# A change to a kernel

A Trainium2 kernel in raw Bass. Each change is traced through the code before it is run; then its result is given, and at the end why.

## The inputs

From the reference program:

~~~python
D_MODEL = 1024
BATCH = 1
SEQ = 256
DEPTH = 1
HEAD_DIM = 64
SCALE = HEAD_DIM ** -0.5
EPS = 1e-6
NEG = -1e30
DIL_PAIRS = ((128, 1), (512, 4), (2048, 16))
N_DIL_GROUPS = len(DIL_PAIRS)
HEADS_A = 8
WIDTH_A = N_DIL_GROUPS * HEADS_A * HEAD_DIM
OUT_A = HEADS_A * HEAD_DIM
ROT_DIM_A = HEAD_DIM // 4
THETA_PARTIAL = 500000.0
HEADS_B_Q = 8
HEADS_B_KV = 2
WIDTH_B_Q = HEADS_B_Q * HEAD_DIM
WIDTH_B_KV = HEADS_B_KV * HEAD_DIM
OUT_B = WIDTH_B_Q
Q_BLOCK = 128
GRID_W = 64
THETA_AXIAL = 10000.0
N_BRANCHES = 2
IN_COLS = 3 * WIDTH_A + WIDTH_B_Q + 2 * WIDTH_B_KV + N_BRANCHES * D_MODEL
N_EXPERTS = 32
TOP_K = 4
D_FF = 1024
SWIGLU_LIMIT = 7.0
SWIGLU_ALPHA = 1.702
EXPERT_BLOCK = 128
DEPTH_2 = 2
N_MIXERS = 3
GDN_DK = 128
GDN_DV = 128
GDN_HEADS = D_MODEL // GDN_DK
GDN_CONV = 4
GDN_CHUNK = 64
GDN_QK = GDN_HEADS * GDN_DK
GDN_V = GDN_HEADS * GDN_DV
GDN_IN = 2 * GDN_QK + 2 * GDN_V + 2 * GDN_HEADS
MOBA_DH = 128
MOBA_HEADS = D_MODEL // MOBA_DH
MOBA_BLOCK = 256
def setup_inputs(seed=0):
    out = dict(first_inputs(seed))
    for name, value in second_inputs(seed + 1).items():
        if name != "x":
            out[name + "_2"] = value
    return out
def setup_inputs(seed=0):
    import zlib
    import numpy as np
    out = dict(_drawn_inputs(seed))
    spreads = {}
    factors = {'qn_a': 3.053,
     'kn_a': 5.092,
     'qn_b': 3.459,
     'b_gate_up': 4.705,
     'b_down': 5.343,
     'a_norm_g_2': 22.807}
    for name, (base, spread) in spreads.items():
        noise = np.random.default_rng([zlib.crc32(name.encode()), seed]).standard_normal(out[name].shape)
        drawn = base * np.exp(spread * noise) if base else spread * noise
        out[name] = jnp.asarray(drawn.astype(out[name].dtype))
    for name, factor in factors.items():
        out[name] = (out[name] * factor).astype(out[name].dtype)
    return out
~~~

## The kernel

This version passes the check below. Parts that the changes do not touch are left out, as marked.

~~~python
from contextlib import ExitStack
import numpy as np
import concourse.bass as bass
from concourse import mybir
F32 = mybir.dt.float32
F32R = mybir.dt.float32r
I32 = mybir.dt.int32
U32 = mybir.dt.uint32
ALU = mybir.AluOpType
ACT = mybir.ActivationFunctionType
AX = mybir.AxisListType.X
P = 128
S = 256
NT = S // P
D = 1024
# ... lines 16 to 23 left out
MAXBLK = S * TOPK // BLK + NE
# ... lines 25 to 31 left out
def shape_constants():
# ... lines 33 to 37 left out
    pos = np.arange(S, dtype=np.float32)
# ... lines 39 to 43 left out
    cos_a = np.concatenate([c, c, np.ones((S, 48))], 1)
    sin_a = np.concatenate([-s, s], 1)
    cr, sr = angles((np.arange(S) // 64).astype(np.float32), 16, 10000.0)
    cc, sc = angles((np.arange(S) % 64).astype(np.float32), 16, 10000.0)
# ... lines 48 to 59 left out
    q, k = np.arange(S)[:, None], np.arange(S)[None, :]
# ... lines 61 to 92 left out
W_CHUNKS = ([("q_b", 0, 4608, 512), ("kv_b", 0, 5120, 256)] +
# ... lines 94 to 96 left out
            [("gate", j, 5376 + 512 * j, 512) for j in range(4)])
# ... lines 98 to 105 left out
                events.append(("half", c, tile, half))
# ... lines 107 to 154 left out
TURN_GDN = 16
# ... lines 156 to 222 left out
            events.append(("half", c, tile, 0))
# ... lines 224 to 230 left out
            events.append(("half", c, tile, 1))
# ... lines 232 to 246 left out
def program(nc, t, out):
    ctx = ExitStack()
    with ctx:
# ... lines 250 to 254 left out
        late = sb("late", [P, NT * NG * S])
        res = sb("res", [P, NT, D])
        with ExitStack() as low_scope:
            pre_low = low_scope.enter_context(nc.sbuf_tensor("pre_low", [P, KD, S], F32R))
# ... lines 259 to 267 left out
        with ExitStack() as first_scope:
# ... lines 269 to 271 left out
            with ExitStack() as high_scope:
                pre_high = high_scope.enter_context(nc.sbuf_tensor("pre_high", [P, KD, S], F32R))
            actT = sb1("actT", [P, KD, S])
            with ExitStack() as o_scope:
                o_scope.enter_context(nc.sbuf_tensor("ahead_of_o", [P, 3072], F32))
                oT_parts = o_scope.enter_context(nc.sbuf_tensor("oT_parts", [P, 2, 2, 4, S], F32R))
# ... lines 278 to 280 left out
        act_parts = sb("act_parts", [P, 2, KD, S], F32R)
        hid_parts = sb("hid_parts", [P, 2, 22, S], F32R)
        sb("arena_rest", [P, 17920 - 13312])
        ps = ctx.enter_context(nc.psum_tensor("ps", [P, 8, 512], F32))
# ... lines 285 to 310 left out
        qT_a, kT_a = area(0, 12, S), area(3072, 12, S)
        v_a = area(6144, NT, 1536)
        qT_b, kT_b, v_b = area(9216, 4, S), area(10240, S), area(10496, NT, P)
# ... lines 314 to 327 left out
        xT = area(6144, KD, S)
# ... lines 329 to 357 left out
        v_step, a_step, p_step = sem("vector_step"), sem("scalar_step"), sem("pool_step")
# ... lines 359 to 400 left out
        (late_in, ba_in, ln_in, silu_done, gd_logits, gd_soft, gd_g, gd_gc, gd_cols, gd_decay,
         un_turned, un_squared, un_summed, un_scale, un_ready, un_back, un_evac, v_turned, v_scaled,
         gd_pair, gd_diff, gd_e, gd_lt, iv_ct, iv_t1, iv_t1s, iv_y, iv_x, fin_pe, fin_dve, fin_act,
         o_squared, o_summed, o_scale, o_gated, ln_mean, ln_square, ln_scale, ln_done,
# ... lines 405 to 423 left out
        qT, kT = area(0, H2, S), area(2048, H2, S)
        vT = ring[:, 5, 0:H2 * S].rearrange("p (h n) -> p h n", n=S)
        aT = area(4096, 4, 512)
        vb = area(6144, 4, 512)
        k_dec, k_beta = area(8192, 2, 512), area(9216, 2, 512)
        o_gdn = area(8192, NT, D)
# ... lines 430 to 433 left out
        conv = area(10240, 2, S)
# ... lines 435 to 437 left out
        U0, w1T = area(2048, 2, 512), area(3072, 2, 512)
        state, U1 = area(10240, 2, 512), area(11264, 2, 512)
# ... lines 440 to 457 left out
        qT_m, kT_m, v_m = area(2048, H2, S), area(4096, H2, S), area(6144, NT, D)
        o_m = area(8192, NT, D)
        heads_m, swap_m = area(10240, 2, 512), area(11264, P)
        probs_m, probsT_m = area(11392, 2, S), area(11904, S)
# ... lines 462 to 628 left out
        def _(pe):
# ... lines 630 to 666 left out
            def scores(u):
                if u < PAIR_UNITS:
# ... lines 669 to 672 left out
                    for kv in range(2):
                        q = slice(64 * kv, 64 * kv + 64)
                        mm = pe.matmul(ps[:, 4 + kv, 0:S], qT_b[q, pair, tile * P:(tile + 1) * P],
                                       kT_b[q, :], start=True, stop=True)
                else:
# ... lines 678 to 682 left out
                    for g in range(NG):
                        mm = pe.matmul(ps[:, 4 + g // 2, (g % 2) * S:(g % 2 + 1) * S],
# ... lines 685 to 693 left out
            def weighted(u):
                pe.wait_ge(pt_act, u + 1)
                pe.wait_ge(probs_ready, min(u + 2, UNITS))
                if u < PAIR_UNITS:
                    pe.wait_ge(v_ready, 2)
                    for kv in range(2):
                        for kt in range(2):
                            j = 2 * kv + kt
                            mm = pe.matmul(ps[:, 5, S + 64 * kv:S + 64 * kv + 64],
# ... lines 703 to 705 left out
                else:
# ... lines 707 to 711 left out
                    for j in range(6):
                        g, kt = divmod(j, 2)
                        mm = pe.matmul(ps[:, 5, S:S + 64], probsT[:, j * P:(j + 1) * P],
# ... lines 715 to 939 left out
            for kind, n in GDN_TIMELINE:
                if kind == "conv":
# ... lines 942 to 944 left out
                    for k in range(KD):
                        at = P * (n % 4)
                        mm = pe.matmul(ps[:, g % GB, 0:S], raw_place(load, KD, 512)[:, k, at:at + P],
# ... lines 948 to 965 left out
                elif kind == "unit_turn":
# ... lines 967 to 970 left out
                    src = (qT, kT)[which]
# ... lines 972 to 978 left out
                else:
# ... lines 980 to 988 left out
                    elif kind == "pair":
# ... lines 990 to 995 left out
                        for j in range(4):
# ... lines 997 to 1002 left out
                            mm = pe.matmul(ps[:, 7, c], kT[:, h, s], qT[:, h, s], start=True,
                                           stop=True)
                        mm.then_inc(gd_pair, 1)
                    elif kind == "left_turn":
                        pe.wait_ge(iv_x, FIRST_XT[n])
                        if n == 0:
                            pe.wait_ge(v_scaled, 4)
                        else:
                            pe.wait_ge(iv_x, FIRST_X[n - 1])
                        for j, at in eighths:
                            mm = pe.matmul(ps[at, 3, j], XT_64[at, n, j], ident[at, at], start=True,
                                           stop=True)
                        mm.then_inc(iv_y, 1)
            for z in range(2, 4):
                read_out(pe, G_Z + z)
            def left_product(n):
                group, b = n % 4, 4 * (n % 2)
                if n < 20:
                    pe.wait_ge(iv_ct, n + 1)
                pe.wait_ge(iv_x, 8 + n - 3 if n > 3 else FIRST_X[n])
                if n >= 2:
                    pe.wait_ge(iv_t1s, n - 1)
                if n < 20:
                    for j, at in eighths:
                        mm = pe.matmul(ps[at, b, j], level_ct[at, n % 2, j], X_64[at, group, j],
                                       start=True, stop=True)
                else:
                    for j in range(4):
                        c = slice(64 * j, 64 * j + 64)
                        mm = pe.matmul(ps[64:P, b, c], LT[0:64, group, j * P + 64:(j + 1) * P],
                                       X_64[0:64, group, c], start=True, stop=True)
                mm.then_inc(iv_t1, 1)
            def both_products(n):
                group, b = n % 4, 4 * (n % 2)
                pe.wait_ge(iv_t1s, n + 1)
                if n >= 2:
                    pe.wait_ge(iv_x, 8 + n - 1)
                if n < 20:
                    for j, at in eighths:
                        pe.matmul(ps[at, b + 1, j], XT_64[at, group, j], left[at, n % 2, j],
                                  start=True, stop=True)
                    for j, at in eighths:
                        mm = pe.matmul(ps[at, b + 2, j], left[at, n % 2, j], XT_64[at, group, j],
                                       start=True, stop=True)
                else:
                    for j in range(4):
                        c = slice(64 * j, 64 * j + 64)
                        mm = pe.matmul(ps[0:64, b + 2, c], left[64:P, n % 2, c],
                                       XT_64[64:P, group, c], start=True, stop=True)
                mm.then_inc(iv_y, 1)
            for n in range(24 + 2):
                if n < 24:
                    left_product(n)
                if n >= 2:
                    both_products(n - 2)
            def batch(bank, lhs, rhs, wait):
                for s_, v_ in wait:
                    pe.wait_ge(s_, v_)
                for j in range(4):
                    c = slice(j * P, (j + 1) * P)
                    mm = pe.matmul(ps[:, bank, c], lhs(c), rhs(c), start=True, stop=True)
                mm.then_inc(fin_pe, 1)
            for half in range(2):
                batch(half, lambda c: XT[:, half, c], lambda c: vb[:, half, c],
                      [(iv_x, 8 + 24), (iv_ct, 24)])
# ... lines 1068 to 1091 stand in the diff
            def mixer_out(g, load, first, layer, between):
                for tile in range(NT):
                    for n in range(2):
                        at = None
                        if (tile, n) == (0, 1) and between:
                            at = (KD // 2, between)
# ... lines 1098 to 1104 stand in the diff
                    j, tile = divmod(i, 2)
                    read_out(pe, up_product(layer, j, tile))
                    if layer + i:
                        pe.wait_ge(hid_split, 12 * layer + i)
                    for c in range(FFN_CHUNKS[j] // P):
                        mm = pe.transpose(ps[:, 3, c * P:(c + 1) * P],
                                          hidden[:, i % 2, c * P:(c + 1) * P], ident)
                    mm.then_inc(hid_turned, 1)
                g = G_FFN[layer]
                for tile in range(NT):
                    for part_ in range(2):
                        second(g + 2 * tile + part_, tok(tile), LOAD_FFN[layer] + part_, KD, 512,
                               (TURN_LN1[layer], tile),
                               (2, lambda: turn_normed(4 * layer + 1))
                               if (tile, part_) == (0, 1) else None)
                g += 4
                for j, n in list(enumerate(FFN_CHUNKS))[1:]:
                    for part_ in range(2):
                        for tile in range(NT):
                            second(g, tok(tile), LOAD_FFN[layer] + 2 * j + part_, KD, n)
                            g += 1
                            if part_ == 0:
                                turn_hidden(2 * j - 2 + tile)
                def w2_piece(n, piece, tile):
                    k0, k1 = W2_PARTS[piece]
                    load = LOAD_FFN[layer] + 12 + 3 * n + piece
                    i = g + 2 * n + tile
                    if piece == 0:
                        pe.wait_ge(gemm_free[i % GB], i // GB)
                    s_ = slice(tile * P, (tile + 1) * P)
                    kn = k1 - k0
                    for k in range(kn):
                        split_wait(load, k, kn)
                        mm = exact(ps[:, i % GB, :],
                                   (hid_high[:, k0 + k, s_], hid_low[:, k0 + k, s_]),
                                   [part_place(load, a, kn, 512)[:, k, :] for a in range(2)],
                                   start=(k0 + k == 0), stop=(k0 + k == 21))
                    if piece == 2:
                        mm.then_inc(gemm_ready, 1)
                    elif tile:
                        mm.then_inc(w2_used, 1)
                for piece in range(3):
                    if piece == 2:
                        turn_hidden(10)
                        turn_hidden(11)
                    pe.wait_ge(hid_split, 12 * layer + 4 * (piece + 1))
                    for tile in range(NT):
                        w2_piece(0, piece, tile)
                for tile in range(NT):
                    w2_piece(1, 0, tile)
                for tile in range(NT):
                    w2_piece(1, 1, tile)
                    if layer == 0 and tile:
                        pe.wait_ge(ln_done, 3)
                        turn(6, 0, res)
                    w2_piece(1, 2, tile)
            feed_forward(0)
            m = 0
            for event in MOBA_TIMELINE:
                if event[0] == "half":
                    _, c, tile, half = event
                    g = G_MOBA + 2 * c + tile
                    load = LOAD_MOBA + c
# ... lines 1168 to 1224 left out
        def _(act):
# ... lines 1226 to 1235 left out
            for tile in range(NT):
                for b in range(2):
                    s_ = (slice(None), slice(4 * b, 4 * b + 4), slice(tile * P, (tile + 1) * P))
                    act.wait_ge(turn_done, 2 * tile + b + 1)
                    act.activation(pre_high[s_], xT[s_], ACT.Copy).then_inc(act_high_done, 1)
            def cast_quarter(load, q):
# ... lines 1242 to 1253 left out
                act.activation(part_place(load, 0, kn, n)[:, s_, :],
                               slot(raw_slot(load), kn, n)[:, s_, :], ACT.Copy).then_inc(pre_cast, 1)
            m = 0
            e = 0
            for event in TIMELINE:
# ... lines 1259 to 1261 left out
                if event[0] == "half" and event[3] == 1:
# ... lines 1263 to 1270 left out
                    if kind == "kv_b":
                        act.activation(v_b[:, tile, :], ps[:, bank, P:2 * P], ACT.Copy)\
# ... lines 1273 to 1282 left out
                    elif kind == "v_a":
                        act.activation(v_a[:, tile, group * 512:(group + 1) * 512], ps[:, bank, :],
                                       ACT.Copy).then_inc(gemm_free[bank], 1)
# ... lines 1286 to 1293 left out
                elif event[0] == "turn_heads":
# ... lines 1295 to 1304 left out
                    act.activation(dst, src, ACT.Copy).then_inc(heads_evac, 1)
                    e += 1
                elif event[0] == "attend":
                    i = event[1]
                    if 0 <= i - 1 < UNITS:
                        act.wait_ge(probs_turned, i)
                        act.activation(probsT[:, 0:512], ps[:, 6, :], ACT.Copy).then_inc(pt_act, 1)
                    if i < UNITS:
# ... lines 1313 to 1315 left out
                        if i < PAIR_UNITS:
                            for kv in range(2):
                                ins = act.activation(probs[:, kv * S:(kv + 1) * S],
                                                     ps[:, 4 + kv, 0:S], ACT.Exp,
# ... lines 1320 to 1325 left out
            for b in range(2):
                for tile in range(NT):
                    act.wait_ge(o_turned, 2 * b + tile + 1)
                    act.activation(oT_parts[:, 0, b, :, tile * P:(tile + 1) * P],
                                   ps[:, 4 + 2 * b + tile, :].rearrange("p (c s) -> p c s", s=P),
                                   ACT.Copy).then_inc(act_high_done, 1)
# ... lines 1332 to 1351 left out
            for tile in range(NT):
                for b in range(2):
                    act.wait_ge(turned, 4 + 2 * tile + b + 1)
                    act.activation(pre_high[:, 4 * b:4 * b + 4, tile * P:(tile + 1) * P],
                                   ps[:, 4 + 2 * tile + b, :].rearrange("p (k n) -> p k n", n=P),
                                   ACT.Copy).then_inc(act_high_done, 1)
# ... lines 1358 to 1373 left out
            act.activation(gate_sumT.rearrange("p a b -> p (a b)"), ps[:, 3, 0:2 * P], ACT.Copy)\
# ... lines 1375 to 1378 left out
            with act.Fori(0, blocks) as b:
# ... lines 1380 to 1382 left out
                act.activation(weightsT.rearrange("p a b -> p (a b)"), ps[:, 1, 0:2 * P], ACT.Copy)\
                    .then_inc(m_gtsb, 1)
                act.wait_ge(used[5], b + 1)
                act.activation(y_e, ps[:, 3, :], ACT.Copy).then_inc(m_y, 1)
            for tile in range(NT):
                for b in range(2):
                    act.wait_ge(turned, TURN_X2 + 2 * tile + b + 1)
                    act.activation(actT[:, 4 * b:4 * b + 4, tile * P:(tile + 1) * P],
                                   ps[:, 4 + 2 * tile + b, :].rearrange("p (k n) -> p k n", n=P),
                                   ACT.Copy).then_inc(turn_done, 1)
            act.wait_ge(gd_logits, 1)
            step.on(act.activation(beta, ba[:, :, 0:8], ACT.Sigmoid))
            step.on(act.activation(e_alog, a_log, ACT.Exp))
            n = step.on(act.activation(nab[:, :, 0:8], nab[:, :, 0:8], ACT.Exp))
            act.wait_ge(a_step, n)
            act.activation(lsp[:, :, 0:8], nab[:, :, 0:8], ACT.Ln, bias=ones_col).then_inc(gd_soft, 1)
            for kind, n in GDN_TIMELINE:
                if kind == "conv":
                    read_out(act, G_QKV + n)
                    act.activation((qT, kT, vT)[n // 8][:, n % 8, :], conv[:, n % 2, :], ACT.Silu)\
                        .then_inc(silu_done, 1)
                elif kind == "z":
                    g = G_Z + n
                    act.wait_ge(gemm_ready, g + 1)
                    act.activation(z_rows[:, n % 2, (n // 2) * 512:(n // 2) * 512 + 512],
                                   ps[:, g % GB, :], ACT.Silu).then_inc(gemm_free[g % GB], 1)
                elif kind == "sums":
                    act.wait_ge(gd_cols, 1)
                    step.on(act.activation(e_cum, cum, ACT.Exp))
                    act.activation(k_scale, rest, ACT.Exp).then_inc(gd_decay, 1)
                elif kind == "unit_turn":
                    act.wait_ge(un_turned, n + 1)
                    if n:
                        act.wait_ge(un_summed, n)
                    act.activation(unit_sq, ps[:, 4 + n % 2, :], ACT.Square).then_inc(un_squared, 1)
                elif kind == "unit_back":
                    which, half, tile = n // 4, (n // 2) % 2, n % 2
                    act.wait_ge(un_back, n + 1)
                    act.activation((qT, kT)[which][:, 4 * half:4 * half + 4, tile * P:(tile + 1) * P],
                                   ps[:, 6 + n % 2, :].rearrange("p (j n) -> p j n", n=P), ACT.Copy)\
                        .then_inc(un_evac, 1)
                elif kind == "pair":
                    act.wait_ge(gd_diff, n + 1)
                    act.activation(decay[:, n % 2], decay[:, n % 2], ACT.Exp).then_inc(gd_e, 1)
            def cast_part(load, q):
                k, n = LOAD_SHAPES[load]
                if q == 0:
                    act.wait_ge(loaded2[load % len(RAW_SLOTS)], 16 * (load // len(RAW_SLOTS) + 1))
                    if load >= LOAD_GDN_OUT + 2:
                        used_up(act, load - 2)
                w = k // parts_of(load)
                s_ = slice(w * q, w * q + w)
                act.activation(part_place(load, 0, k, n)[:, s_, :], raw_place(load, k, n)[:, s_, :],
                               ACT.Copy).then_inc(pre_cast, 1)
            def cast_load(load):
                for q in range(parts_of(load)):
                    cast_part(load, q)
            def turn_high(first, tile):
                for b in range(2):
                    act.wait_ge(turned, first + 2 * tile + b + 1)
                    act.activation(act_high[:, 4 * b:4 * b + 4, tile * P:(tile + 1) * P],
                                   ps[:, 4 + 2 * tile + b, :].rearrange("p (k n) -> p k n", n=P),
                                   ACT.Copy).then_inc(act_high_done, 1)
            for n in range(24):
                act.wait_ge(iv_t1, n + 1)
                if n >= 2:
                    act.wait_ge(iv_y, 4 + n - 1)
                rows_64 = slice(0 if n < 20 else 64, P)
                act.activation(left[rows_64, n % 2], ps[rows_64, 4 * (n % 2), 0:256], ACT.Copy)\
                    .then_inc(iv_t1s, 1)
                if n in GDN_SPLITS:
                    cast_part(*GDN_SPLITS[n])
            for i, dst in enumerate((U0[:, 0], U0[:, 1], w1T[:, 0], w1T[:, 1])):
                act.wait_ge(fin_pe, i + 1)
# ... lines 1457 to 1469 stand in the diff
            def ln_squares(i):
                act.wait_ge(ln_mean, i + 1)
                if i % 2:
                    act.wait_ge(ln_square, i)
                act.activation(junk, res[:, i % 2, :], ACT.Square, bias=ln_mu[:, i % 2:i % 2 + 1],
                               accum_out=ln_var[:, i % 2:i % 2 + 1]).then_inc(ln_square, 1)
            def ln_load(place, g_name, b_name, layer):
                act.dma_start(ln_rows[place][:, 0, :], everyone(g_name, layer * D, D))\
                    .then_inc(ln_in, 16)
                act.dma_start(ln_rows[place][:, 1, :], everyone(b_name, layer * D, D))\
                    .then_inc(ln_in, 16)
            def feed_forward(layer):
                for i in range(12):
                    j, tile = divmod(i, 2)
                    n = FFN_CHUNKS[j]
                    g = gate_product(layer, j, tile)
                    act.wait_ge(gemm_ready, g + 1)
                    if i == 0:
                        act.wait_ge(ln_square, 4 * layer + 2)
                    if j:
                        read_out(act, up_product(layer, j - 1, tile))
                    act.activation(silu_g[:, tile, 0:n], ps[:, g % GB, 0:n], ACT.Silu)\
                        .then_inc(gemm_free[g % GB], 1)
                    if j:
                        hidden_out(layer, i - 2)
                    if tile:
                        cast_load(LOAD_FFN[layer] + 2 * j + 2)
                        cast_load(LOAD_FFN[layer] + 2 * j + 3)
                cast_load(LOAD_FFN[layer] + 14)
                hidden_out(layer, 10)
                hidden_out(layer, 11)
                for load in range(LOAD_FFN[layer] + 15, LOAD_FFN[layer] + 18):
                    cast_load(load)
            def mixer_norm(layer):
                first = LOAD_FFN[layer]
                ln_squares(4 * layer)
                cast_part(first, 0)
                turn_high(TURN_LN1[layer], 0)
                for q in range(1, 4):
                    cast_part(first, q)
                cast_part(first + 1, 0)
                ln_squares(4 * layer + 1)
                for q in range(1, 4):
                    cast_part(first + 1, q)
                ln_load(1, "ln2_g_2", "ln2_b_2", layer)
                turn_high(TURN_LN1[layer], 1)
            def hidden_out(layer, i):
                j, tile = divmod(i, 2)
                k = FFN_CHUNKS[j] // P
                act.wait_ge(hid_turned, 12 * layer + i + 1)
                act.activation(hid_high[:, 4 * j:4 * j + k, tile * P:(tile + 1) * P],
                               ps[:, 3, 0:k * P].rearrange("p (j n) -> p j n", n=P), ACT.Copy)\
                    .then_inc(hid_evac, 1)
            act.wait_ge(iv_t1, 24)
            ln_load(0, "ln1_g_2", "ln1_b_2", 0)
            turn_high(TURN_GDN, 1)
            mixer_norm(0)
            feed_forward(0)
            ln_squares(2)
            cast_part(LOAD_MOBA, 0)
            turn_high(TURN_MOBA_IN, 0)
            for q in range(1, 4):
# ... lines 1532 to 1536 left out
            for event in MOBA_TIMELINE:
                if event[0] == "half" and event[3]:
# ... lines 1539 to 1542 left out
                    if kind == "v":
                        act.activation(v_m[:, tile, half * 512:(half + 1) * 512], ps[:, g % GB, :],
                                       ACT.Copy).then_inc(gemm_free[g % GB], 1)
                    else:
# ... lines 1547 to 1549 left out
                        act.activation(four_heads(heads_m[:, m % 2]), four_heads(ps[:, g % GB, :]),
                                       ACT.Copy).then_inc(mb_copied, 1)
                        m += 1
                elif event[0] == "turn_heads":
# ... lines 1554 to 1556 left out
                    act.activation((qT_m if kind == "q" else kT_m)
                                   [:, 4 * half:4 * half + 4, tile * P:(tile + 1) * P],
                                   ps[:, 3, :].rearrange("p (j n) -> p j n", n=P), ACT.Copy)\
# ... lines 1560 to 1563 left out
                elif event[0] == "attend":
# ... lines 1565 to 1574 left out
                    if 0 <= i - 1 < MOBA_UNITS:
# ... lines 1576 to 1580 left out
                        act.activation(probsT_m[:, 0:n], ps[:, 6, 0:n], ACT.Copy).then_inc(mb_pt, 1)
# ... lines 1582 to 1588 left out
        def _(dve):
# ... lines 1590 to 1603 left out
            def low_part(load, q):
# ... lines 1605 to 1608 left out
                dve.tensor_tensor(part_place(load, 1, k, n)[:, s_, :],
                                  raw_place(load, k, n)[:, s_, :],
                                  part_place(load, 0, k, n)[:, s_, :], ALU.subtract)\
# ... lines 1612 to 1615 left out
            def turn_low(first, tile):
                for b in range(2):
                    dve.wait_ge(act_high_done, PRE_HIGHS + first - TURN_GDN + 2 * tile + b + 1)
                    s_ = (slice(None), slice(4 * b, 4 * b + 4), slice(tile * P, (tile + 1) * P))
                    dve.tensor_tensor(act_low[s_], ps[:, 4 + 2 * tile + b, :]
                                      .rearrange("p (k n) -> p k n", n=P), act_high[s_],
                                      ALU.subtract).then_inc(turn_done, 1)
# ... lines 1623 to 1630 left out
            def low_quarter(load, q):
# ... lines 1632 to 1634 left out
                dve.tensor_tensor(part_place(load, 1, kn, n)[:, s_, :],
                                  slot(raw_slot(load), kn, n)[:, s_, :],
                                  part_place(load, 0, kn, n)[:, s_, :], ALU.subtract)\
# ... lines 1638 to 1665 left out
            for tile in range(NT):
                for b in range(2):
                    s_ = (slice(None), slice(4 * b, 4 * b + 4), slice(tile * P, (tile + 1) * P))
                    dve.wait_ge(act_high_done, 2 * tile + b + 1)
                    dve.tensor_tensor(pre_low[s_], xT[s_], pre_high[s_], ALU.subtract)\
# ... lines 1671 to 1673 left out
            for event in TIMELINE:
# ... lines 1675 to 1677 left out
                if event[0] == "half" and event[3] == 1:
# ... lines 1679 to 1736 left out
                    elif kind == "gate":
# ... lines 1738 to 1744 left out
                elif event[0] == "attend":
                    i = event[1]
                    u = i - 2
                    if 0 <= u < UNITS:
# ... lines 1749 to 1751 left out
                        if u < PAIR_UNITS:
                            pair, tile = divmod(u, 2)
                            dst = o_b[:, tile].rearrange("p (k j e) -> p k j e", k=2, e=HD)[:, :, pair]
                            dve.tensor_tensor(dst, ps[:, 5, S:S + 128]
# ... lines 1756 to 1758 left out
                        else:
                            h, tile = divmod(u - PAIR_UNITS, 2)
                            dve.tensor_scalar(o_a[:, tile, h * HD:(h + 1) * HD], ps[:, 5, S:S + HD],
                                              inv[:, 0:1], None, ALU.mult).then_inc(o_ready, 1)
                    u = i - 1
                    if 0 <= u < UNITS:
                        if u >= PAIR_UNITS:
                            dve.wait_ge(probs_turned, u + 1)
                            dve.tensor_copy(probsT[:, 512:768], ps[:, 7, 0:S]).then_inc(pt_dve, 1)
# ... lines 1768 to 1772 left out
                    if i < UNITS:
                        dve.wait_ge(scores_ready, i + 1)
                        if i < PAIR_UNITS:
                            n = step.on(dve.tensor_reduce(peak, ps[:, 4:6, 0:S], AX, ALU.max))
# ... lines 1777 to 1788 left out
            for b in range(2):
                for tile in range(NT):
                    s_ = slice(tile * P, (tile + 1) * P)
                    dve.wait_ge(act_high_done, 4 + 2 * b + tile + 1)
                    dve.tensor_tensor(oT_parts[:, 1, b, :, s_],
                                      ps[:, 4 + 2 * b + tile, :].rearrange("p (c s) -> p c s", s=P),
                                      oT_parts[:, 0, b, :, s_], ALU.subtract).then_inc(oT_ready, 1)
# ... lines 1796 to 1821 left out
            for tile in range(NT):
                for b in range(2):
                    s_ = (slice(None), slice(4 * b, 4 * b + 4), slice(tile * P, (tile + 1) * P))
                    dve.wait_ge(act_high_done, 8 + 2 * tile + b + 1)
                    dve.tensor_tensor(pre_low[s_], ps[:, 4 + 2 * tile + b, :]
                                      .rearrange("p (k n) -> p k n", n=P), pre_high[s_],
                                      ALU.subtract).then_inc(turn_done, 1)
# ... lines 1829 to 1968 left out
            for q in (1, 3):
                low_rows = slice(NE * q, NE * q + NE)
                ins = dve.tensor_tensor(bias_parts[low_rows], raw_bias[low_rows],
                                        bias_parts[low_rows], ALU.subtract)
# ... lines 1973 to 2029 left out
            four_v = lambda ap: ap.rearrange("p (j n) -> p j n", n=P)
            by_64 = lambda ap: ap.rearrange("p (h n) -> p h n", n=64)
            def pair_decay(group):
# ... lines 2033 to 2035 left out
                for j in range(4):
                    at = 8 * tile + 4 * half + j
                    ins = dve.tensor_scalar(e[:, j * P:(j + 1) * P], ps[:, 4, j * P:(j + 1) * P],
                                            cum[:, at:at + 1], 0.0, ALU.subtract, ALU.min)
# ... lines 2040 to 2043 left out
                c = step.on(dve.tensor_tensor(aT[:, group], ps[:, 7, :], e, ALU.mult))
                d = step.on(dve.tensor_tensor(LT[:, group], ps[:, 6, :], e, ALU.mult))
                after(c)
                step.on(dve.tensor_tensor(four_v(aT[:, group]), four_v(aT[:, group]),
                                          tri[:, None, :].broadcast_to([P, 4, P]), ALU.mult))
                after(d)
                full, by = four_v(LT[:, group]), four_v(ps[:, 5, :])
# ... lines 2051 to 2056 left out
            def first_left(group):
# ... lines 2058 to 2064 left out
                dve.tensor_tensor(x3, ident_64[:, None, :].broadcast_to([P, 4, 64]), x3,
                                  ALU.subtract).then_inc(iv_x, 1)
# ... lines 2067 to 2071 left out
            for kind, n in GDN_TIMELINE:
                if kind == "conv":
                    g = G_QKV + n
                    x, y = ps[:, g % GB, 0:S], conv[:, n % 2, :]
# ... lines 2076 to 2079 left out
                    for back in (1, 2, 3):
                        after(c)
                        ins = dve.scalar_tensor_tensor(y[:, back:], x[:, 0:S - back],
# ... lines 2083 to 2087 left out
                elif kind == "sums":
                    dve.wait_ge(gd_gc, 1)
                    c = step.on(dve.tensor_copy(cum, ps[:, 3, 0:16]))
                    after(c)
                    dve.tensor_tensor(rest, ps[:, 3, 16:24], cum[:, 0:8], ALU.subtract)\
                        .then_inc(gd_cols, 1)
                    dve.wait_ge(gd_decay, 1)
                    c = step.on(dve.tensor_tensor(bg, beta[:, 1, :], e_cum[:, 8:16], ALU.mult))
                    after(c)
                elif kind == "unit_turn":
                    which, half, tile = n // 4, (n // 2) % 2, n % 2
                    r = unit_ss[:, 4 * (n % 2):4 * (n % 2) + 4]
                    dve.wait_ge(un_squared, n + 1)
                    dve.tensor_reduce(r, four_v(unit_sq), AX, ALU.add).then_inc(un_summed, 1)
                    dve.wait_ge(un_scale, n + 1)
                    if n >= 2:
                        dve.wait_ge(un_back, n - 1)
                    dve.scalar_tensor_tensor(four_v(unit[:, n % 2]), four_v(ps[:, 4 + n % 2, :]),
                                             1.0 if which else HD2 ** -0.5,
                                             r[:, :, None].broadcast_to([P, 4, P]), ALU.mult,
                                             ALU.mult).then_inc(un_ready, 1)
                    dve.wait_ge(un_ready, n + 1)
                    if which:
                        by = (k_scale if tile == 0 else bg)[:, 4 * half:4 * half + 4]
                        c = step.on(dve.tensor_tensor(
                            four_v((k_dec if tile == 0 else k_beta)[:, half]), four_v(unit[:, n % 2]),
                            by[:, :, None].broadcast_to([P, 4, P]), ALU.mult))
                elif kind == "v_turn":
                    half, tile = n // 2, n % 2
                    dve.wait_ge(v_turned, n + 1)
                    dve.tensor_tensor(four_v(vb[:, 2 * tile + half]), four_v(ps[:, 3, :]),
                                      beta[:, tile, 4 * half:4 * half + 4, None]
                                      .broadcast_to([P, 4, P]), ALU.mult).then_inc(v_scaled, 1)
                elif kind == "pair":
                    pair_decay(n)
                    if n == 0:
                        dve.wait_ge(late_in, 16)
                    first_left(n)
            copy_left(3)
            for place in range(len(RAW_SLOTS), RING):
                dve.wait_ge(used[expert_chunk_in(place)], blocks)
            for z in range(4):
                read_out(dve, G_Z + z)
            def gained(tile):
                z = z_rows[:, tile, :].rearrange("p (h n) -> p h n", n=P)
                return step.on(dve.tensor_tensor(z, z, o_gain[:, None, :].broadcast_to([P, 8, P]),
                                                 ALU.mult))
            for n in range(24):
                group, b = n % 4, 4 * (n % 2)
                dve.wait_ge(iv_y, 4 + n + 1)
                if n < 20:
                    step.on(dve.tensor_tensor(X_64[:, group], X_64[:, group], ps[:, b + 1, 0:256],
                                              ALU.subtract))
                    dve.tensor_tensor(XT_64[:, group], XT_64[:, group], ps[:, b + 2, 0:256],
                                      ALU.subtract).then_inc(iv_x, 1)
                else:
                    if n == 20:
                        dve.wait_ge(iv_ct, 20)
                    dve.tensor_scalar(four_v(XT[:, group])[0:64, :, 64:P],
                                      by_64(ps[0:64, b + 2, 0:256]), -1.0, None, ALU.mult)\
                        .then_inc(iv_x, 1)
                if n in (1, 3):
                    z_gained = gained(n // 2)
# ... lines 2151 to 2167 stand in the diff
                halves = []
                for half in range(2):
                    src = ps[:, half, :] if tile == 0 else row_half(o_gdn, 1, half)
                    if tile == 0:
                        dve.wait_ge(o_squared, half + 1)
                    halves.append(step.on(dve.tensor_tensor(
                        row_half(o_gated_rows, tile, half), src, row_half(z_rows, tile, half),
                        ALU.mult)))
                return halves[1]
            def head_sums(tile):
                dve.wait_ge(o_squared, 2 * tile + 2)
                dve.tensor_reduce(o_ss[:, 8 * tile:8 * tile + 8],
                                  junk_o.rearrange("p (h n) -> p h n", n=P), AX, ALU.add)\
                    .then_inc(o_summed, 1)
            def scaled_heads(tile, gated):
                dve.wait_ge(o_scale, tile + 1)
                after(gated)
# ... lines 2185 to 2205 stand in the diff
            turn_low(TURN_GDN, 1)
            def ln_add(tile, n, g):
                dve.wait_ge(gemm_ready, g + 1)
                part_ = res[:, tile, n * 512:(n + 1) * 512]
                dve.scalar_tensor_tensor(part_, part_, ALPHA, ps[:, g % GB, :], ALU.mult, ALU.add,
                                         accum_out=ln_sum[:, 2 * tile + n:2 * tile + n + 1])\
                    .then_inc(gemm_free[g % GB], 1)
            def norm_sum(i, products):
                tile = i % 2
                for g in products:
                    read_out(dve, g)
                mu = ln_mu[:, tile:tile + 1]
                c = step.on(dve.tensor_tensor(mu, ln_sum[:, 2 * tile:2 * tile + 1],
                                              ln_sum[:, 2 * tile + 1:2 * tile + 2], ALU.add))
                after(c)
                dve.tensor_scalar(mu, mu, -1.0 / D, None, ALU.mult).then_inc(ln_mean, 1)
                dve.wait_ge(ln_mean, i + 1)
            def norm_rows(i, place):
                tile = i % 2
                x = res[:, tile, :]
                dve.wait_ge(ln_in, 32 * (i // 2 + 1))
                if i:
                    dve.wait_ge(ln_done, i)
                c = step.on(dve.scalar_tensor_tensor(ln_gained, x, ln_mu[:, tile:tile + 1],
                                                     ln_rows[place][:, 0, :], ALU.add, ALU.mult))
                dve.wait_ge(ln_scale, i + 1)
                after(c)
                dve.scalar_tensor_tensor(x, ln_gained, ln_var[:, tile:tile + 1],
                                         ln_rows[place][:, 1, :], ALU.mult, ALU.add)\
                    .then_inc(ln_done, 1)
            def mixer_norm(layer, g):
                first = LOAD_FFN[layer]
                for n in range(2):
                    ln_add(0, n, g + n)
                norm_sum(4 * layer, (g, g + 1))
                norm_rows(4 * layer, 0)
                ln_add(1, 0, g + 2)
                low_part(first, 0)
                turn_low(TURN_LN1[layer], 0)
                low_part(first, 1)
                low_part(first, 2)
                ln_add(1, 1, g + 3)
                norm_sum(4 * layer + 1, (g + 2, g + 3))
                low_part(first, 3)
                low_part(first + 1, 0)
                norm_rows(4 * layer + 1, 0)
                for q in range(1, 4):
                    low_part(first + 1, q)
                turn_low(TURN_LN1[layer], 1)
            def feed_forward(layer, next_load):
                first = LOAD_FFN[layer]
                def hidden_split(i):
                    j, tile = divmod(i, 2)
                    k = FFN_CHUNKS[j] // P
                    s_ = (slice(None), slice(4 * j, 4 * j + k), slice(tile * P, (tile + 1) * P))
                    dve.wait_ge(hid_evac, 12 * layer + i + 1)
                    dve.tensor_tensor(hid_low[s_], ps[:, 3, 0:k * P]
                                      .rearrange("p (j n) -> p j n", n=P), hid_high[s_],
                                      ALU.subtract).then_inc(hid_split, 1)
                def gated_hidden(j, tile):
                    n = FFN_CHUNKS[j]
                    i = 2 * j + tile
                    u = up_product(layer, j, tile)
# ... lines 2269 to 2300 left out
                if next_load:
                    low_part(next_load, 0)
                    turn_low(TURN_MOBA_IN, 0)
# ... lines 2304 to 2310 left out
                if next_load:
                    turn_low(TURN_MOBA_IN, 1)
# ... lines 2313 to 2315 left out
            for event in MOBA_TIMELINE:
                if event[0] == "half" and event[3]:
# ... lines 2318 to 2326 left out
                    x3, y3 = four_v(ps[:, g % GB, :]), four_v(heads_m[:, m % 2])
# ... lines 2328 to 2376 left out
            for tile in range(NT):
                turn_low(TURN_MOBA_OUT, tile)
# ... lines 2379 to 2394 left out
def kernel(**inputs):
# ... lines 2396 to 2408 left out
    out = nc.dram_tensor("out_0_dram", (1, S, D), _mybir.dt.float32, kind="ExternalOutput").ap()
# ... lines 2410 to 2412 left out
~~~

## The check

Each version is built for the chip and then run in the instruction-level simulator with its race detector on. The run must end, and the outputs must be finite and agree with the reference within bounds. A version can fail by a data race, a semaphore race, a deadlock, NaN or inf, wrong values, a read of memory that it has not written, or a refusal by the build. The simulator fills memory that was never written with NaN and refuses most reads of bytes that still belong to an earlier tile.

## Change 1, to the kernel above

~~~diff
--- before.py
+++ after.py
@@ -1068,24 +1068,27 @@
             for half in range(2):
                 batch(2 + half, lambda c: k_beta[:, half, c], lambda c: XT[:, 2 + half, c], [])
             for half in range(2):
+                batch(half, lambda c: aT[:, half, c], lambda c: U0[:, half, c],
+                      [(fin_act, half + 1)])
+            for half in range(2):
                 batch(4 + half, lambda c: XT[:, 2 + half, c], lambda c: vb[:, 2 + half, c], [])
             for half in range(2):
-                batch(6 + half, lambda c: k_dec[:, half, c], lambda c: U0[:, half, c],
-                      [(fin_act, half + 1)])
-            for half in range(2):
-                batch(half, lambda c: aT[:, half, c], lambda c: U0[:, half, c], [])
+                batch(6 + half, lambda c: k_dec[:, half, c], lambda c: U0[:, half, c], [])
             for half in range(2):
                 batch(2 + half, lambda c: w1T[:, half, c], lambda c: state[:, half, c],
-                      [(fin_act, 2 + half + 1), (fin_dve, 3 + half)])
+                      [(fin_act, 2 + half + 1), (fin_dve, half + 1)])
             for half in range(2):
-                batch(4 + half, lambda c: qT[:, 4 * half + c.start // P, P:S],
-                      lambda c: state[:, half, c], [(fin_dve, half + 1)])
-            for half in range(2):
-                batch(6 + half, lambda c: aT[:, 2 + half, c], lambda c: U1[:, half, c],
-                      [(fin_dve, 4 + half + 1)])
+                batch(half, lambda c: qT[:, 4 * half + c.start // P, P:S],
+                      lambda c: state[:, half, c], [(o_squared, half + 1)])
             def turn_gated(tile):
                 pe.wait_ge(o_gated, tile + 1)
                 turn(4, tile, o_gated_rows)
+            pe.wait_ge(fin_act, 6)
+            turn_gated(0)
+            for half in range(2):
+                batch(6 + half, lambda c: aT[:, 2 + half, c], lambda c: U1[:, half, c],
+                      [(fin_dve, 2 + half + 1)])
+            pe.wait_ge(fin_dve, 6)
             def turn_normed(i):
                 pe.wait_ge(ln_done, i + 1)
                 turn(5, i % 2, res)
@@ -1098,7 +1101,6 @@
                         if (tile, n) == (1, 1):
                             at = (2, lambda: turn_normed(4 * layer))
                         second(g + 2 * tile + n, tok(tile), load + n, KD, 512, (first, tile), at)
-            turn_gated(0)
             mixer_out(G_GDN_OUT, LOAD_GDN_OUT, TURN_GDN, 0, lambda: turn_gated(1))
             def feed_forward(layer):
                 def turn_hidden(i):
@@ -1457,13 +1459,16 @@
                 act.wait_ge(iv_y, 4 + 24)
                 act.activation(dst, ps[:, i, :], ACT.Copy).then_inc(fin_act, 1)
             for half in range(2):
-                act.wait_ge(fin_pe, 9 + half)
+                act.wait_ge(fin_pe, 5 + half)
                 act.activation(junk_o[:, half * 512:(half + 1) * 512], ps[:, half, :], ACT.Square)\
                     .then_inc(o_squared, 1)
+            for half in range(2):
+                act.wait_ge(fin_pe, 7 + half)
+                act.activation(U1[:, half], ps[:, 4 + half, :], ACT.Copy).then_inc(fin_act, 1)
             turn_high(TURN_GDN, 0)
             act.wait_ge(o_summed, 1)
             for half in range(2):
-                act.wait_ge(fin_dve, 9 + half)
+                act.wait_ge(fin_dve, 7 + half)
                 act.activation(junk_o[:, half * 512:(half + 1) * 512],
                                o_gdn[:, 1, half * 512:(half + 1) * 512], ACT.Square)\
                     .then_inc(o_squared, 1)
@@ -2151,17 +2156,6 @@
                 if n in GDN_SPLITS:
                     low_part(*GDN_SPLITS[n])
             dve.wait_ge(iv_y, 4 + 24)
-            for half in range(2):
-                dve.wait_ge(fin_pe, 5 + half)
-                dve.tensor_copy(U1[:, half], ps[:, 4 + half, :]).then_inc(fin_dve, 1)
-            for half in range(2):
-                dve.wait_ge(fin_pe, 7 + half)
-                dve.tensor_copy(state[:, half], ps[:, 6 + half, :]).then_inc(fin_dve, 1)
-            dve.wait_ge(fin_dve, 2)
-            for half in range(2):
-                dve.wait_ge(fin_pe, 11 + half)
-                dve.tensor_tensor(U1[:, half], U1[:, half], ps[:, 2 + half, :], ALU.subtract)\
-                    .then_inc(fin_dve, 1)
             row_half = lambda ap, tile, half: ap[:, tile, half * 512:(half + 1) * 512]
             after(z_gained)
             def gate(tile):
@@ -2185,21 +2179,29 @@
                 o3 = o_gated_rows[:, tile, :].rearrange("p (h n) -> p h n", n=P)
                 dve.tensor_tensor(o3, o3, o_ss[:, 8 * tile:8 * tile + 8, None]
                                   .broadcast_to([P, 8, P]), ALU.mult).then_inc(o_gated, 1)
+            gated = gate(0)
             head_sums(0)
-            gated = gate(0)
+            for half in range(2):
+                dve.wait_ge(fin_pe, 9 + half)
+                dve.tensor_copy(state[:, half], ps[:, 6 + half, :]).then_inc(fin_dve, 1)
+            scaled_heads(0, gated)
+            for half in range(2):
+                dve.wait_ge(fin_act, 5 + half)
+                dve.wait_ge(fin_pe, 11 + half)
+                dve.tensor_tensor(U1[:, half], U1[:, half], ps[:, 2 + half, :], ALU.subtract)\
+                    .then_inc(fin_dve, 1)
             for half in range(2):
                 dve.wait_ge(fin_pe, 13 + half)
-                dve.tensor_tensor(four_v(row_half(o_gdn, 1, half)), four_v(ps[:, 4 + half, :]),
+                dve.tensor_tensor(four_v(row_half(o_gdn, 1, half)), four_v(ps[:, half, :]),
                                   e_cum[:, 8 + 4 * half:12 + 4 * half, None].broadcast_to([P, 4, P]),
                                   ALU.mult).then_inc(fin_dve, 1)
-            scaled_heads(0, gated)
+            turn_low(TURN_GDN, 0)
             for half in range(2):
-                dve.wait_ge(fin_dve, 7 + half)
+                dve.wait_ge(fin_dve, 5 + half)
                 dve.wait_ge(fin_pe, 15 + half)
                 dve.tensor_tensor(row_half(o_gdn, 1, half), row_half(o_gdn, 1, half),
                                   ps[:, 6 + half, :], ALU.add).then_inc(fin_dve, 1)
-            turn_low(TURN_GDN, 0)
-            dve.wait_ge(fin_dve, 10)
+            dve.wait_ge(fin_dve, 8)
             gated = gate(1)
             head_sums(1)
             scaled_heads(1, gated)
~~~

### Trace

1. Hunks in order.
- PE batches: `aT·U0` (banks 0,1) moves up to `fin_pe` 5-6, `XT·vb` (banks 4,5) becomes 7-8, and `k_dec·U0` (banks 6,7) becomes 9-10. `w1T·state` (banks 2,3) stays 11-12. `qT·state` moves to banks 0,1 as 13-14. `turn_gated(0)` comes before `aT·U1` (banks 6,7, 15-16), followed by `pe.wait_ge(fin_dve, 6)`.
- PE: the old `turn_gated(0)` before `mixer_out` is removed.
- ACT: the squares wait for `fin_pe` 5+half. Two copies into `U1` are added as `fin_act` 5-6. The tile 1 squares wait for `fin_dve` 7+half.
- DVE: the block with the U1 copies, state copies and U1 subtracts is removed.
- DVE: new order is gate(0), head_sums(0), state copies (`fin_dve` 1-2), scaled_heads(0), U1 subtracts (3-4), `o_gdn` products (5-6), turn_low, `o_gdn` adds (7-8), wait for 8.

2. Numbering. PE runs eight pairs, so `fin_pe` ends at 16. The printed ACT waits are 1 to 4 for the U0/w1T copies of banks 0 to 3, 5,6 for the squares of banks 0,1 and 7,8 for banks 4,5. The DVE waits are 9,10 for banks 6,7, 11,12 for banks 2,3, 13,14 for banks 0,1 and 15,16 for banks 6,7. Each matches the batch that wrote the bank it reads.

3. `fin_act`: the four U0/w1T copies give 1-4, the new pair 5-6. PE waits `half + 1` for U0 and `2 + half + 1` for w1T. `k_dec·U0` now has an empty wait list, but PE has already passed `fin_act` 2 for `aT·U0`, so U0 is complete.

4. `fin_dve`: state is 1-2, and `w1T·state` waits for `half + 1`. The corrected U1 is 3-4, and `aT·U1` waits for `2 + half + 1`. The decayed product is 5-6, and the add waits for `5 + half`. The sum is 7-8; ACT waits for `7 + half` and DVE for 8. The total falls from 10 to 8, and no printed wait still asks for 9 or 10.

5. Does `aT·U0` overwrite U0 in PSUM before it is evacuated? Half 0 writes bank 0 after `fin_act` 1, the copy out of bank 0; half 1 writes bank 1 after `fin_act` 2. Both banks are free.

6. Banks 4,5 take `XT·vb`. The n=23 inverse product used banks 4,5,6. ACT's read of bank 4 is behind `iv_t1s`, which `both_products` waits for as `n + 1` = 24. DVE's reads of banks 5,6 are behind `iv_x` 32, waited for by the first batch. Banks 6,7 follow the same waits.

7. Banks 0,1 are the sharpest place. Batches 13-14 overwrite what ACT squares and what gate(0) reads through `src = ps[:, half, :]`. The PE wait is `(o_squared, half + 1)`, which covers ACT alone. Does anything cover DVE? Batches 11-12 come first on PE and wait for `fin_dve` 1 and 2. These increments sit on the state copies, issued after both gate(0) multiplies and head_sums(0). The Trainium skill's PSUM page states that the VectorE queue is strict FIFO. For completed reads there is a stronger line: `head_sums(0)` leads to nothing PE waits on here, but each state copy is a later DVE instruction and its increment fires on its completion. The VectorE page says the next op does not start until the pipe empties, and warns that this is no data-visibility fence for a write; here the earlier access is a PSUM read, whose input is consumed by then. That page also says an op that is not held starts earlier, so the drain alone is not the argument; the reads of two multiplies and a reduce still precede in FIFO order the completion of a copy that itself waits for `fin_pe` 9.

8. Do ACT and DVE meet in one bank? Gate(0) half h waits for `o_squared` h+1, which ends ACT's read of bank h. ACT can then be in bank 1 while DVE is in bank 0, or in banks 4,5 for U1. Different banks do not collide.

9. Batches 11-12 write banks 2,3, last read by ACT for w1T; `fin_act` 3,4 are in the list. Batches 15-16 write banks 6,7, last read by the state copies; `fin_dve` 3,4 are past 2. `turn_gated(0)` fills banks 4,5, as ACT's `4 + 2 * tile + b` shows, after `pe.wait_ge(fin_act, 6)`, the last read of those banks. `turn_gated(1)` uses 6,7 and waits for `o_gated` 2, which follows DVE's `fin_dve` 8.

10. U1 has a new writer. ACT copies half h, `fin_act` 5+h; DVE waits for it and for `fin_pe` 11+h, subtracts in place, and PE waits for `fin_dve` 3+h. An fp32 PSUM source and SBUF destination are legal on ACT. The first write now comes after `fin_pe` 7 instead of 5, so earlier PE users of those bytes are still covered.

11. The removed `dve.wait_ge(fin_dve, 2)` guarded the read of U1 after DVE's own copy. That copy is gone and `fin_act` 5+half replaces the guard.

12. `o_gdn[:, 1]` covers columns 9216-10240, the bytes of `k_beta`. `k_beta` was last read at `fin_pe` 3-4; DVE writes from 13 on. `qT` at 0-2048 does not overlap U0 at 2048.

13. Deadlock walk. ACT squares need `fin_pe` 5,6; gate(0) needs the squares; head_sums(0) follows. State copies need `fin_pe` 9,10, which need nothing from gate(0). PE gets 11-12, then 13-14. `o_scale` is raised in unprinted lines after `o_summed`, as scaled_heads(0) already required. It raises `o_gated` 1, PE turns, ACT's turn_high follows its U1 copies, DVE subtracts and multiplies to 6, PE issues 15-16 once 4 is reached and passes `fin_dve` 6. DVE's turn_low needs `act_high_done`, which ACT's turn_high raises after a turn PE has already made. No cycle.

14. `mixer_out` reuses the product banks. `fin_dve` 6 ends the reads of banks 0,1, and 4 ended those of 2,3. Tile 1 work then depends on `o_gated` 2, raised without PE.

15. The squares and gate(0) now write `junk_o` and `o_gated_rows` before batches 7-10 have read `XT`, `vb[2:4]` and `k_dec`. Do they share bytes? Their placement is in left-out lines, so this stays open. `junk_o` itself is reused only after `o_summed` 1.

16. Weighing: counts, banks and operand waits all fit. The riskiest new access is `qT·state` into banks 0,1 under gate(0)'s read, closed by `(fin_dve, half + 1)` on batches 11-12. The unseen placement of `junk_o` and `o_gated_rows` is the remaining doubt. The forecast is a pass.

Verdict before the run: it passes the check (chance of passing: 77 in 100).

### Result

The version passed the check. It also gave the right result on a Trainium2 chip.

## Why change 1 passed

A near version failed with a data race:

~~~text
PsumBankConflict: PSUM bank conflict (core 0): Activation READ(ps) and the earlier DVE READ(ps) both use PSUM bank 0, partitions 0-31, and nothing orders them: the earlier instruction is DVE instruction #1186 and engine Activation is only synchronized with DVE instructions through #1185.
Prior Instruction I-9413 : DVE TensorTensor wait:S[gdn_products]>=5 out=[dt.float32@arena_set+12288:[[17920, 128], [1, 512]]] in=[dt.float32@ps_set:[[4096, 128], [1, 512]], dt.float32@rows_set:[[2048, 128], [1, 512]]] op=AluOpType.mult  update:S[vector_step]++1
[cut]
~~~

From that version to this one:

~~~diff
--- before.py
+++ after.py
@@ -2164,5 +2164,5 @@
                     src = ps[:, half, :] if tile == 0 else row_half(o_gdn, 1, half)
                     if tile == 0:
-                        dve.wait_ge(fin_pe, 5 + half)
+                        dve.wait_ge(o_squared, half + 1)
                     halves.append(step.on(dve.tensor_tensor(
                         row_half(o_gated_rows, tile, half), src, row_half(z_rows, tile, half),
~~~

The easiest break is two engines reading one PSUM bank. After `fin_pe` 5, ACT squares bank 0 into `junk_o`, and `gate(0)` on DVE reads the same bank through `src = ps[:, half, :]`. The change moves `gate(0)` ahead of `head_sums(0)`, whose `dve.wait_ge(o_squared, 2 * tile + 2)` came first in the old order. The only guard left before each gate read is `dve.wait_ge(o_squared, half + 1)` inside `gate`, and the square carries that increment.

The near version had `dve.wait_ge(fin_pe, 5 + half)` there. Both engines were then released by the same product. The message names this pair: a DVE TensorTensor with `wait:S[gdn_products]>=5` and an Activation READ, both on bank 0, partitions 0-31, unordered. The deciding rule is in the message and in the Trainium skill's PSUM page: two engines on one bank and quadrant collide, reads against reads included, and colliding reads mostly return wrong data. The near version was not run on a chip.

PE's reuse of banks 0 and 1 is held by `(fin_dve, half + 1)` on `w1T·state`. Those increments come from the state copies, issued on DVE after both gate reads. `(o_squared, half + 1)` on `qT·state` covers ACT. The deferred U1 subtraction is held by `dve.wait_ge(fin_act, 5 + half)`.

The trace in hindsight. The forecast was right. Step 8 decided it: gate half h waits for `o_squared` h+1, the near version's missing order; step 7 closed PE's overwrite. Step 6 is false in "The n=23 inverse product used banks 4,5,6": with b = 4 and n not below 20 it uses 4 and 6, and bank 5 was last used at n=19. Step 14 is false in "raised without PE": `o_gated` 2 needs `fin_pe` 15 and 16, which PE has issued earlier. Step 15 rested on left-out placement. The message puts the gate output at arena+12288, clear of `vb` and `k_dec`; the places of `XT` and `junk_o` are unprinted, and the pass on simulator and chip shows no harm from them.

To carry over. When a DVE read of a PSUM bank is moved ahead of an operation that waited for ACT's read of that bank, check that the moved read itself waits for ACT's increment. Sharing only the producer's semaphore leaves the two reads unordered.
